# A change to a kernel

A Trainium2 kernel in raw Bass. Each change is traced through the code before it is run; then its result is given, and at the end why.

## The inputs

From the reference program:

~~~python
D_MODEL = 1024
BATCH = 1
SEQ = 256
DEPTH = 2
CHUNK = 64
Q_BLOCK = 128
EPS = 1e-6
HEAD_DIM = 64
FOX_HEADS = 8
FOX_W = FOX_HEADS * HEAD_DIM
SB_HEADS = 8
SB_W = SB_HEADS * HEAD_DIM
MLA_HEADS = 8
MLA_Q_RANK = 384
MLA_KV_RANK = 256
MLA_NOPE = 64
MLA_ROPE = 32
MLA_V = 64
MLA_W = MLA_HEADS * MLA_V
ROPE_BASE = 10000.0
N_BRANCH = 3
D_FF = -(-8 * D_MODEL // (3 * 256)) * 256
SPLIT_WIDTHS = (3 * FOX_W, FOX_HEADS, MLA_Q_RANK, MLA_KV_RANK, MLA_ROPE, 3 * SB_W, N_BRANCH * D_MODEL)
IN_WIDTH = int(sum(SPLIT_WIDTHS))
SPLIT_POINTS = [int(p) for p in np.cumsum(SPLIT_WIDTHS)[:-1]]
GRID_W = 64
CTX_LEN = 256
NEG_INF = -1e30
NA_HEADS = 8
NA_HEAD_DIM = 64
NA_WIDTH = NA_HEADS * NA_HEAD_DIM
NA_KH = 8
NA_KW = 16
SGU_GROUPS = 8
SGU_WIDTH = D_MODEL - NA_WIDTH
SGU_GROUP_DIM = SGU_WIDTH // SGU_GROUPS
SGU_CHUNK = 128
HYB_IN = 3 * NA_WIDTH + 2 * SGU_WIDTH
RET_HEADS = 8
RET_QK_DIM = D_MODEL // RET_HEADS
RET_V_DIM = 2 * RET_QK_DIM
RET_CHUNK = 128
D_FF_2 = 2816
def setup_inputs(seed=0):
    out = dict(first_inputs(seed))
    for name, value in second_inputs(seed + 1).items():
        if name != "x":
            out[name + "_2"] = value
    return out
def setup_inputs(seed=0):
    import zlib
    import numpy as np
    out = dict(_drawn_inputs(seed))
    spreads = {}
    factors = {'b_ada': 3.357,
     'g_mla_q': 8.0,
     'g_mla_kv': 4.997,
     'na_rpb_2': 27.712,
     'ffn_conv_b_2': 5.203,
     'sgu_b_2': 2.843}
    for name, (base, spread) in spreads.items():
        noise = np.random.default_rng([zlib.crc32(name.encode()), seed]).standard_normal(out[name].shape)
        drawn = base * np.exp(spread * noise) if base else spread * noise
        out[name] = __import__('jax').numpy.asarray(drawn.astype(out[name].dtype))
    for name, factor in factors.items():
        out[name] = (out[name] * factor).astype(out[name].dtype)
    return out
~~~

## The kernel

This version passes the check below. Parts that the changes do not touch are left out, as marked.

~~~python
from contextlib import ExitStack
import numpy as np
import concourse.bass as bass
from concourse import mybir
F32 = mybir.dt.float32
F32R = mybir.dt.float32r
BF16 = mybir.dt.bfloat16
I32 = mybir.dt.int32
ACT = mybir.ActivationFunctionType
ALU = mybir.AluOpType
AX = mybir.AxisListType
P = 128
# ... lines 13 to 18 left out
W = H * DH
WT = W // P
# ... lines 21 to 147 left out
        out += [gate[ends[b] * KD:ends[b + 1] * KD], stationary(i[n][l])]
    out += [stationary(i["w_out"][l])]
    g, u = stationary(i["w_ffn_gate"][l]), stationary(i["w_ffn_up"][l])
    for f in range(FT):
        out += [g[f * KD:f * KD + KD], u[f * KD:f * KD + KD]]
    out += [stationary(i["w_ffn_down"][l])]
    return panels(out)
def tape_block2(i, j):
    out = []
    if j == 0:
        q, k, v, su, sg = np.split(i["hyb_w_in_2"][0], 5, axis=1)
        out += [stationary(q), stationary(k), streaming(sg), stationary(su), streaming(v), stationary(i["hyb_w_out_2"][0])]
    else:
        w = i["ret_w_in_2"][0]
        q, k, v, g = np.split(w, [D, 2 * D, 2 * D + H * RV], axis=1)
        out += [stationary(q), stationary(k), streaming(v), stationary(g), stationary(i["ret_w_out_2"][0])]
    w, w_out = stationary(i["ffn_w_in_2"][j]), i["ffn_w_out_2"][j]
    for c, (first, last) in enumerate(parts_of(j)):
        for f in made_before(j, c):
            out += [w[f * KD:(f + 1) * KD], w[(FT + f) * KD:(FT + f + 1) * KD]]
        out += [stationary(w_out[first * P:last * P])]
    return panels(out)
def parts_of(j):
    return list(zip(CHUNKS_2[j][:-1], CHUNKS_2[j][1:]))
def made_before(j, c):
    ends = [0] + [min(last + 1, FT) for _, last in parts_of(j)]
    return range(ends[c], ends[c + 1])
def ada_tape(w):
    return w.T.reshape(-1, P, w.shape[0])
def bias_window(rpb):
    t = np.arange(T)
    row, col = t // GRID, t % GRID
    dr = row[None, :] - row[:, None] + RPB_H // 2
    dc = np.clip(col[None, :] - col[:, None], -(WIN - 1), WIN - 1) + RPB_W // 2
    return np.ascontiguousarray(rpb[:, dr, dc].reshape(H, 2, P, T).transpose(2, 1, 0, 3))
def feature_major(v):
    return np.asarray(v).reshape(-1, P).T
class Signal:
    def __init__(self, sem, per_layer):
        self.sem, self.per_layer = sem, per_layer
    def __call__(self, n, layer=0):
        assert 0 <= n < 2 * self.per_layer
        return self.sem, layer * self.per_layer + n + 1
def branch_at(i):
    b, rest = divmod(i - H - 2, H)
    return b if rest == 0 and 0 <= b < N_BRANCH else None
def order_block1():
    o = ["stat_mix", "fox_f"] + [f"fox_qk{f}" for f in range(2 * WT)] + ["fox_v0", "fox_v1"]
    o += [f"lat{f}" for f in range(KQ + KKV)] + ["k_rope", "k_swap"]
    o += [f"sb_qk{f}" for f in range(2 * WT)] + ["sb_v0", "sb_v1", "stat_q", "stat_kv"]
    o += [f"mla_q{f}" for f in range(WT)] + [f"q_{n}{f}" for n in ("rope", "swap") for f in range(2)]
    o += [f"mla_k{f}" for f in range(WT)] + ["mla_v0", "mla_v1"]
    for i in range(STEPS + 3):
        if i < STEPS:
            o += [f"score{i}", f"gate{i}"]
        if branch_at(i) is not None:
            o += [f"branch{branch_at(i)}_{f}" for f in range(KD)]
        if 1 <= i <= STEPS:
            o.append(f"keys{i - 1}")
        if 2 <= i < STEPS + 2:
            o.append(f"pv{i - 2}")
    o += [f"w_out{f}" for f in range(KD)] + ["stat_ffn"]
    for f in range(FT):
        o += [f"ffn_gate{f}", f"ffn_up{f}"]
    return o + [f"down{f}" for f in range(KD)]
def order_block2():
    def ffn(j):
        o = [f"norm{2 + 2 * j}"]
        for c in range(len(parts_of(j))):
            o += [f"conv{j}_{f}_{n}" for f in made_before(j, c) for n in range(2)]
# ... lines 218 to 224 stand in the diff
        n = i - 2
        if 0 <= n < 2 * H:
            o += [f"na_keys{2 * n + q}" for q in range(2)] if n < H else [f"na_keys{H + n}"]
        if i >= 3:
            o.append(f"na_pv{i - 3}")
    o += [f"out0_0_{f}" for f in range(KD)] + ["post0"] + ffn(0)
    o += ["norm3"] + [f"ret_qk{f}" for f in range(2 * H)] + [f"ret_v{c}_{b}" for c in range(4) for b in range(4)]
    o += [f"ret_g{f}" for f in range(RVT)]
    for i in range(H + 3):
        if i < H:
            o += [f"ret_score{i}_0", f"ret_score{i}_1"]
        if 0 <= i - 1 < H:
            o.append(f"ret_o{i - 1}")
        if 0 <= i - 2 < H:
            o.append(f"ret_mean{i - 2}")
        if 0 <= i - 3 < H:
            o.append(f"ret_var{i - 3}")
    return o + [f"out2_0_{f}" for f in range(KD)] + ["post2"] + ffn(1)
def two_blocks(nc, tape, ada_first_in, adas, consts, par1, cond_in, pos_in, x_in, par2_in, misc_in, ctx_in, bias_in,
               sgu_w_in, sgu_b_in, axial, dist_in, mask_in, out):
    n_panels = tape.shape[0]
    assert n_panels % RING == 0
    cat, n_const = columns(shape_constants())
    ORDER = order_block1()
    GROUP = {name: g for g, name in enumerate(ORDER)}
    ORDER2 = order_block2()
    GROUP2 = {name: g for g, name in enumerate(ORDER2)}
    with ExitStack() as ctx:
        def sb(name, *shape, dt=F32):
            return ctx.enter_context(nc.sbuf_tensor(name, [P, *shape], dt))
        def semaphore(name):
            return ctx.enter_context(nc.semaphore(name))
        def signal(name, per_layer):
            return Signal(semaphore(name), per_layer)
        with nc.sbuf_tensor("ring", [P, RING, PANEL], F32) as ring:
            pass
        ring_l = sb("ring_l", RING, PANEL, dt=F32R)
        ring_r = sb("ring_r", RING, PANEL, dt=F32R)
        x = sb("x", KD, T2)
        cst = sb("cst", n_const)
        par1_all = sb("par1_all", DEPTH, N_PAR1)
        par = sb("par", N_PAR1)
        ada_sums = sb("ada_sums", N_ADA, 2)
        mod = sb("mod", N_ADA, 2)
        gs_mix = sb("gs_mix", KD)
        gs_ffn = sb("gs_ffn", KD)
        rope_c = sb("rope_c", T)
        rope_s = sb("rope_s", T)
        par2 = sb("par2", DEPTH, N_PAR2)
        misc = sb("misc", N_MISC)
        gains = sb("gains", 4, 2, KD)
        ada_junk = sb("ada_junk", D, dt=BF16)
        ps = ctx.enter_context(nc.psum_tensor("ps", [P, BANKS, 512], F32))
        WORK = 26232
        with nc.sbuf_tensor("work", [P, WORK + (ADA_SLOTS + N_COND) * D], F32) as work:
            pass
        ALIGN = 8
        taken = [0]
        parts = [0]
        def shaped(v, shape):
            if len(shape) == 2:
                v = v.rearrange("p (a b) -> p a b", a=shape[0])
            if len(shape) == 3:
                v = v.rearrange("p (a b c) -> p a b c", a=shape[0], b=shape[1])
            return v
        def place(*shape):
            a = -(-taken[0] // ALIGN) * ALIGN
            taken[0] = a + int(np.prod(shape))
            assert taken[0] <= work.shape[1], taken[0]
            return a
# ... lines 295 to 368 left out
        branches_r, branches_l = u2_r, u2_l
        BASE2 = taken[0]
        na_qk = carve(2 * WT, T2)
        NA_V = place(4, W)
        na_v = at(NA_V, 4, W)
        sgu_w, sgu_b = carve(H, P), carve(WT, P)
        na_bias = carve(2, H, T)
        SGU = place(2 * WT, T2)
        sgu_in = at(SGU, 2 * WT, T2)
# ... lines 378 to 380 left out
        mix_t = carve(2, T2)
# ... lines 382 to 501 left out
        assert all(freed is x_ready for freed, _ in LAST_IN_BANK.values())
# ... lines 503 to 548 left out
        mix_whole = signal("mix_whole", WT)
        mix2_round = signal("mix2_round", WT)
        mix2_made = signal("mix2_made", WT)
# ... lines 552 to 595 left out
        for f in range(4):
            FREED2[f"sgu_g{f}"], FREED2[f"sgu_u{f}"] = (sgu_copied, f), (sgu_copied, 4 + f)
            FREED2[f"na_v{f}"], FREED2[f"mix{f}"] = (na_v_made, f), (mix_biased, f)
# ... lines 599 to 626 left out
        def gelu_part(c):
            b = (WT, WT + 2, 0, 2)[c]
            return sgu_in[:, b:b + 2, :].rearrange("p a b -> p (a b)")
# ... lines 630 to 637 left out
        READ, READ2 = {}, {}
# ... lines 639 to 666 left out
        def _(pe):
# ... lines 668 to 812 left out
                        pe.wait_ge(*stick_made(h, l))
                    cols = slice(h * DH, (h + 1) * DH)
                    pe.matmul(dst, lhsT=v[:, 0, cols], rhs=keys[:, s % 2, 0:T], start=True, stop=False)
                    pe.matmul(dst[:, P:T], lhsT=v[:, 1, cols], rhs=keys[:, s % 2, T:3 * P], start=False, stop=True)\
                        .then_inc(group_done.sem, 1)
                for i in range(STEPS + 3):
                    if i < STEPS:
                        score(i)
                        project(f"gate{i}", uk)
                    b = branch_at(i)
                    if b is not None:
                        pe.wait_ge(*y_made((b + 1) * H - 1, l))
                        for f in range(KD):
                            project(f"branch{b}_{f}", pairs(y_r, y_l, WT))
                    if 1 <= i <= STEPS:
                        by_keys(i - 1)
                    if 2 <= i < STEPS + 2:
                        weighted_values(i - 2)
                for f in range(KD):
                    project(f"w_out{f}", pairs(mix_r, mix_l, KD), (lambda k: mix_made(k, l)) if f == 0 else None)
                stat("stat_ffn", [(squared, KD + k, sq[:, k, :]) for k in range(KD)])
                for f in range(FT):
                    project(f"ffn_gate{f}", uk, (lambda k: u_made(KD + k, l)) if f == 0 else None)
                    project(f"ffn_up{f}", uk)
                for f in range(KD):
                    project(f"down{f}", pairs(hidden_r, hidden_l, FT), (lambda k: hidden_made(k, l)) if f == 0 else None)
                assert tile_at[0] == TILES_1
            base[0], tile_at[0] = DEPTH * PANELS_1, 0
            def open2(name):
                g = GROUP2[name]
                if g >= BANKS:
                    freed, n = FREED2[ORDER2[g - BANKS]]
                    pe.wait_ge(*freed(n))
                return bank2(name)
            def project2(name, moving, ready=None):
                n = moving[0][0].shape[-1]
                linear(open2(name)[:, 0:n], moving, ready).then_inc(group2_done.sem, 1)
                READ2[name] = tile_at[0] // TILES_PER_PANEL
            def stat2(name, sig, m, src, n):
                dst = open2(name)[:, 0:n]
                for k in range(KD):
                    pe.wait_ge(*sig(m * KD + k))
                    mm = pe.matmul(dst, lhsT=const("ones"), rhs=src[:, k, 0:n], start=(k == 0), stop=(k == KD - 1))
                mm.then_inc(group2_done.sem, 1)
            def values2(names):
                blocks = [pairs(u2_r, u2_l, KD, slice(b * P, (b + 1) * P)) for b in range(4)]
                for mm in stream([open2(n) for n in names], blocks):
                    mm.then_inc(group2_done.sem, 1)
                READ2[names[-1]] = tile_at[0] // TILES_PER_PANEL
            def feed_forward2(j):
                m = 2 + 2 * j
                n = T2 if j == 0 else T
                stat2(f"norm{m}", squared2, m, SQ_OF[m], n)
                uk = pairs(u2_r, u2_l, KD, slice(0, n))
                h_r, h_l = hidden2[j]
                slots = h_r.shape[1]
                for c, (first, last) in enumerate(parts_of(j)):
                    for f in made_before(j, c):
                        for half in range(2):
                            ready = (lambda k: u2_made((m - 1) * KD + k)) if f == half == 0 else None
                            project2(f"conv{j}_{f}_{half}", uk, ready)
                    for f in range(KD):
                        project2(f"out{1 + 2 * j}_{c}_{f}", [(h_r[:, k % slots, :], h_l[:, k % slots, :]) for k in range(first, last)],
                                 (lambda k: hidden2_made(j * FT + first + k)) if f == 0 else None)
                stat2(f"post{1 + 2 * j}", y2_squared, 1 + 2 * j, YSQ_OF[1 + 2 * j], n)
            stat2("norm0", squared2, 0, SQ_OF[0], T)
            stat2("norm1", squared2, 1, SQ_OF[1], T2)
            uk = pairs(u2_r, u2_l, KD)
            for f in range(2 * WT):
                project2(f"na_qk{f}", uk, (lambda k: u2_made(k)) if f == 0 else None)
# ... lines 883 to 889 stand in the diff
                dst = open2(f"mix{t}")
                for b in range(4):
                    for g in range(2):
                        c0 = (2 * t + g) * DH
# ... lines 894 to 899 stand in the diff
                if n == 0:
                    pe.wait_ge(*na_qk_made(2 * WT - 1))
                if n < H:
                    for q in range(2):
                        dst = open2(f"na_score{na_part(n, q)}")
                        pe.matmul(dst, lhsT=q_t[:, q * P:(q + 1) * P], rhs=k_t, start=True, stop=True)\
                            .then_inc(group2_done.sem, 1)
                    return
                dst = open2(f"na_score{na_part(n, 0)}")
                for q in range(2):
                    mm = pe.matmul(dst[:, q * T:(q + 1) * T], lhsT=q_t[:, T + q * P:T + (q + 1) * P], rhs=k_t[:, T:T2],
                                   start=True, stop=True)
                mm.then_inc(group2_done.sem, 1)
            def na_by_keys(n):
                for q in range(2):
                    pe.wait_ge(*na_probs_made(2 * n + q))
                    if q == 0 or n < H:
                        dst = open2(f"na_keys{na_part(n, q)}")
                    for k in range(4 if n < H else 2):
                        c = k * P if n < H else k * T + q * P
                        mm = pe.transpose(dst[:, c:c + P], na_probs[:, n % 3, q, k * P:(k + 1) * P], const("ident"))
                    if q == 1 or n < H:
                        mm.then_inc(group2_done.sem, 1)
            def na_values(n):
                h, r = n % H, slice(64 * (n % 2), 64 * (n % 2) + 64)
                dst = open2(f"na_pv{n}")[r, 0:T]
                pe.wait_ge(*na_keys_made(na_part(n, 1 if n < H else 0)))
                if n == 0:
                    pe.wait_ge(*na_v_made(3))
                ks = range(4) if n < H else range(2)
                for k in ks:
                    mm = pe.matmul(dst, lhsT=na_v[:, k if n < H else 2 + k, h * DH:(h + 1) * DH], rhs=na_keys[:, n % 2, k, :],
                                   start=(k == 0), stop=(k == ks[-1]))
                mm.then_inc(group2_done.sem, 1)
            for i in range(2 * H + 3):
                if i < 2 * H:
                    na_scores(i)
                if 0 <= i - 2 < 2 * H:
                    na_by_keys(i - 2)
                if i >= 3:
                    na_values(i - 3)
            pe.wait_ge(*na_y_made(2 * H - 1))
            pe.wait_ge(*mix2_made(WT - 1))
            for f in range(KD):
                project2(f"out0_0_{f}", pairs(branches_r, branches_l, KD))
            stat2("post0", y2_squared, 0, YSQ_OF[0], T2)
            feed_forward2(0)
            assert tile_at[0] == TILES_2[0]
            stat2("norm3", squared2, 3, SQ_OF[3], T2)
            for f in range(2 * H):
                project2(f"ret_qk{f}", pairs(u2_r, u2_l, KD, slice(0, T if f < H else T2)),
                         (lambda k: u2_made(2 * KD + k)) if f == 0 else None)
            for c in range(4):
                values2([f"ret_v{c}_{b}" for b in range(4)])
            for f in range(RVT):
                project2(f"ret_g{f}", pairs(u2_r, u2_l, KD, slice(0, T)))
            def ret_scores(h):
                for b in range(2):
                    dst = open2(f"ret_score{h}_{b}")
                    if h == b == 0:
                        pe.wait_ge(*rot_made(2 * H - 1))
                        pe.wait_ge(*rot_ctx(H - 1))
                    for k in range(2):
                        c0 = (2 * b + k) * P
                        mm = pe.matmul(dst[:, k * T:(k + 1) * T], lhsT=ret_k[:, h, c0:c0 + P], rhs=ret_q[:, h, :],
                                       start=True, stop=True)
                    mm.then_inc(group2_done.sem, 1)
            def ret_values(h):
                dst = open2(f"ret_o{h}")
                pe.wait_ge(*ret_decayed(2 * h + 1))
                if h == 0:
# ... lines 971 to 999 left out
        def _(act):
            base = [0]
            made = [RING]
            def round_panels(n):
                while made[0] < n:
# ... lines 1005 to 1008 left out
                    act.activation(ring_r[:, q % RING, :], ring[:, q % RING, :], ACT.Copy).then_inc(rounded, 1)
# ... lines 1010 to 1032 left out
            with act.Fori(0, DEPTH) as l:
# ... lines 1034 to 1044 left out
                def queries_keys(branch, dst):
                    for f in range(2 * WT):
                        act.wait_ge(*done(f"{branch}_qk{f}", l))
                        act.activation(dst[:, f, :], bank(f"{branch}_qk{f}")[:, 0:T], ACT.Copy,
# ... lines 1049 to 1076 left out
                for f in range(KQ + KKV):
                    act.wait_ge(*done(f"lat{f}", l))
                    act.activation(latent[:, f, :], bank(f"lat{f}")[:, 0:T], ACT.Copy).then_inc(lat_made.sem, 1)
# ... lines 1080 to 1087 left out
                for f in range(KQ + KKV):
                    act.wait_ge(*lat_norm(f, l))
                    act.activation(lat_r[:, f, :], latent[:, f, :], ACT.Copy).then_inc(lat_round.sem, 1)
                for n, dst in enumerate((mla_q, mla_k)):
                    for f in range(WT):
                        name = f"mla_{'qk'[n]}{f}"
                        act.wait_ge(*done(name, l))
                        act.activation(dst[:, f, :], bank(name)[:, 0:T], ACT.Copy).then_inc(nope_made.sem, 1)
# ... lines 1096 to 1118 left out
                def second_half(s):
                    b, h = divmod(s, H)
                    if b < 2:
                        act.wait_ge(*done(f"keys{s}", l))
                        act.activation(keys[:, s % 2, :], bank(f"keys{s}")[:, 0:3 * P], ACT.Copy)\
# ... lines 1124 to 1127 left out
                for i in range(STEPS + 3):
# ... lines 1129 to 1143 left out
                    if 2 <= i < STEPS + 2:
# ... lines 1145 to 1149 left out
                        act.activation(y_r[r, h // 2, :], bank(f"pv{i - 2}")[r, 0:T], ACT.Copy).then_inc(y_round.sem, 1)
                for f in range(KD):
                    act.wait_ge(*merged_made(KD + f, l))
                    act.activation(mix_r[:, f, :], merged[:, f, :], ACT.Copy).then_inc(mix_round.sem, 1)
# ... lines 1154 to 1159 left out
                def round_hidden(f):
                    act.wait_ge(*ffn_whole(f, l))
                    act.activation(hidden_r[:, f, :], ffn_h[:, f % 3, :], ACT.Copy).then_inc(hidden_round.sem, 1)
# ... lines 1163 to 1210 left out
            def outputs(m, c, n_parts, beside=None):
                for f in range(KD):
# ... lines 1213 to 1216 left out
                    if c == 0:
                        act.activation(Y_OF[m][:, f, :], src, ACT.Copy).then_inc(y2_copied.sem, 1)
# ... lines 1219 to 1228 left out
            def feed_forward2(j, beside):
# ... lines 1230 to 1237 left out
                            act.wait_ge(*conv_whole(j * FT + f - 2))
                        act.wait_ge(*done2(name))
                        act.activation(conv[:, half, f % 2, :], bank2(name)[:, 0:n], ACT.Identity,
                                       bias=par2_of(j, "conv_b", at, 1), scale=par2_of(j, "conv_w", 2 * FT + at, 1))\
                            .then_inc(conv_mid.sem, 1)
                        finished2(name)
                def gate_sigma(f):
                    g = j * FT + f
                    act.wait_ge(*conv_made(2 * g))
                    if f >= 2:
                        act.wait_ge(*conv_silu(g - 2))
                    sigmoid(conv[:, 2, f % 2, :], conv[:, 0, f % 2, :], conv_soft, g)
                def round_hidden(f):
                    g = j * FT + f
                    act.wait_ge(*conv_whole(g))
                    if f >= slots:
                        part = [c for c, (a, b) in enumerate(parts_of(j)) if a <= f - slots < b][0]
                        act.wait_ge(*done2(f"out{1 + 2 * j}_{part}_{KD - 1}"))
                    act.activation(h_r[:, f % slots, :], raw[:, f % 2, :], ACT.Copy).then_inc(hidden2_round.sem, 1)
                for c, (first, last) in enumerate(parts_of(j)):
                    for f in made_before(j, c):
                        beside(f)
                        mids(f)
                        gate_sigma(f)
                        if f >= 1:
                            round_hidden(f - 1)
                    if last == FT:
                        round_hidden(FT - 1)
                    outputs(1 + 2 * j, c, len(parts_of(j)))
            act.wait_ge(*x_ready(KD - 1, DEPTH))
            act.dma_start(x[:, :, T:T2], ctx_in).then_inc(loaded["ctx"], 16)
            act.dma_start(na_bias, bias_in).then_inc(loaded["na"], 16)
            act.dma_start(sgu_w, sgu_w_in).then_inc(loaded["na"], 16)
            act.dma_start(sgu_b, sgu_b_in).then_inc(loaded["na"], 16)
            act.dma_start(rope_c[:, :], axial[:, 0, :]).then_inc(loaded["axial"], 16)
            act.dma_start(rope_s[:, :], axial[:, 1, :]).then_inc(loaded["axial"], 16)
            norm_in(0, lambda k: x_ready(k, DEPTH), None)
            act.wait_ge(loaded["ctx"], 16)
            norm_in(1, lambda k: scaled2(k), 0)
            for f in range(2 * WT):
                act.wait_ge(*done2(f"na_qk{f}"))
                act.activation(na_qk[:, f, :], bank2(f"na_qk{f}"), ACT.Copy, scale=DH ** -0.5 if f < WT else 1.0)\
                    .then_inc(na_qk_made.sem, 1)
                finished2(f"na_qk{f}")
                load_ada2_pair(f)
            def gelu(c):
                part, t = gelu_part(c), sgu_t[:, c % 2, :]
                if c >= 2:
                    act.wait_ge(*gelu_made(c - 2))
                act.activation(t, part, ACT.Square).then_inc(gelu_sq.sem, 1)
                act.wait_ge(*gelu_in(c))
                act.activation(t, t, ACT.Exp, scale=-2.0 * (2.0 / np.pi) ** 0.5).then_inc(gelu_soft.sem, 1)
                act.wait_ge(*gelu_soft(3 * c))
                act.activation(t, t, ACT.Ln, bias=1.0).then_inc(gelu_soft.sem, 1)
                act.wait_ge(*gelu_soft(3 * c + 1))
                act.activation(t, t, ACT.Exp, scale=-1.0).then_inc(gelu_soft.sem, 1)
            for half, name in enumerate(("sgu_g", "sgu_u")):
                for f in range(4):
                    act.wait_ge(*done2(f"{name}{f}"))
                    act.activation(sgu_in[:, WT + f if half == 0 else f, :], bank2(f"{name}{f}"), ACT.Copy)\
                        .then_inc(sgu_copied.sem, 1)
                    finished2(f"{name}{f}")
                    if f % 2 == 1:
                        act.wait_ge(*sgu_copied(4 * half + f))
                        gelu(2 * half + f // 2)
                if half == 0:
                    for b in range(4):
                        act.wait_ge(*ln_steps(2 + b))
                        act.activation(sgu_t[:, b // 2, (b % 2) * W:(b % 2 + 1) * W], sgu_in[:, WT + b, :], ACT.Square,
                                       accum_out=ln_var[:, b:b + 1]).then_inc(ln_sq.sem, 1)
                    act.wait_ge(*ln_sq(3))
# ... lines 1309 to 1322 stand in the diff
                    if q == 0 or n < H:
                        part = na_part(n, q)
                        if n >= 3:
                            act.wait_ge(*done2(f"na_keys{na_part(n - 3, 1 if n - 3 < H else 0)}"))
                        act.wait_ge(*done2(f"na_score{part}"))
                        src = bank2(f"na_score{part}")
                        if n < H:
                            act.activation(p[:, q, T:T2], src[:, T:T2], ACT.Copy).then_inc(na_copied.sem, 1)
                        else:
                            act.activation(p[:, :, 0:T], src.rearrange("p (q k) -> p q k", q=2), ACT.Copy)\
                                .then_inc(na_copied.sem, 1)
                for q in range(2):
                    act.wait_ge(*na_max_made(na_part(n, q if n < H else 0)))
                    cols = slice(0, T2 if n < H else T)
                    act.activation(p[:, q, cols], p[:, q, cols], ACT.Exp, bias=na_max[:, n, q:q + 1],
                                   accum_out=na_sum[:, n, q:q + 1]).then_inc(na_exp.sem, 1)
            act.wait_ge(*mix2_made(WT - 1))
            for i in range(2 * H + 3):
                if i < 2 * H:
                    na_softmax(i)
                n = i - 2
                if 0 <= n < 2 * H:
                    for q in range(2 if n < H else 1):
                        name = f"na_keys{na_part(n, q)}"
                        act.wait_ge(*done2(name))
                        if n < H:
                            act.activation(na_keys[:, n % 2, :, q * P:(q + 1) * P],
                                           bank2(name).rearrange("p (k q) -> p k q", k=4), ACT.Copy).then_inc(na_keys_made.sem, 1)
                        else:
                            act.activation(na_keys[:, n % 2, 0:2, :], bank2(name).rearrange("p (k q) -> p k q", k=2), ACT.Copy)\
                                .then_inc(na_keys_made.sem, 1)
                if i >= 3:
                    n = i - 3
                    h, r = n % H, slice(64 * (n % 2), 64 * (n % 2) + 64)
                    act.wait_ge(*done2(f"na_pv{n}"))
                    act.activation(branches_r[r, h // 2, 0:T] if n < H else branches_r[r, h // 2, T:T2],
                                   bank2(f"na_pv{n}")[r, 0:T], ACT.Copy).then_inc(na_y_round.sem, 1)
            load_ada2_pair(2 * WT)
            outputs(0, 0, 1, lambda f: load_ada2_pair(2 * WT + f + 1) if 2 * WT + f + 1 < ADA_LATE // 2 else None)
            load_ada2_pair(ADA_LATE // 2)
            norm_in(2, lambda k: x2_made(k), 3)
            load_ada2_pair(ADA_LATE // 2 + 1)
            def beside(f):
                for t in ada2_beside(f):
                    load_ada2(t)
            feed_forward2(0, beside)
            act.wait_ge(*x2_made(2 * KD - 1))
            act.dma_start(ret_mask, mask_in).then_inc(loaded["mask"], 16)
            norm_in(3, lambda k: x2_made(KD + k), 0)
            act.wait_ge(*u2_made(3 * KD - 1))
            act.dma_start(ret_dist, dist_in).then_inc(loaded["dist"], 16)
            for f in range(2 * H):
                if f >= H:
                    act.wait_ge(*done2(f"ret_qk{f}"))
                    act.activation(ret_k[:, f - H, T:T2], bank2(f"ret_qk{f}")[:, T:T2], ACT.Copy).then_inc(rot_ctx.sem, 1)
                finished2(f"ret_qk{f}")
            for c in range(4):
                for b in range(4):
                    act.wait_ge(*done2(f"ret_v{c}_{b}"))
                    act.activation(ret_v[:, b, c * 512:(c + 1) * 512], bank2(f"ret_v{c}_{b}"), ACT.Copy)\
                        .then_inc(ret_v_made.sem, 1)
                    finished2(f"ret_v{c}_{b}")
            def decay_powers(h):
                act.wait_ge(loaded["dist"], 16)
                for d, dst in enumerate((decay[:, h % 2], decay_b)):
                    if d == 0 and h >= 2:
                        act.wait_ge(*ret_decayed(2 * (h - 2) + 1))
                    if d == 1 and h >= 1:
                        act.wait_ge(*decay_made(h - 1))
                    act.activation(dst, ret_dist[:, 4 * d:4 * d + 4, :], ACT.Exp,
                                   scale=misc_of("log_decay")[:, d * H + h:d * H + h + 1]).then_inc(decay_exp.sem, 1)
            decay_powers(0)
            for f in range(RVT):
                act.wait_ge(*done2(f"ret_g{f}"))
                act.activation(ret_g[:, f, :], bank2(f"ret_g{f}")[:, 0:T], ACT.Copy).then_inc(ret_g_made.sem, 1)
# ... lines 1398 to 1406 left out
            for i in range(H + 6):
                if i + 1 < H:
                    decay_powers(i + 1)
                if 0 <= i - 1 < H:
# ... lines 1411 to 1414 left out
                    act.activation(ret_o[:, h % 3], bank2(f"ret_o{h}").rearrange("p (a t) -> p a t", a=2), ACT.Copy)\
# ... lines 1416 to 1433 left out
                if 0 <= i - 5 < H:
                    h = i - 5
                    act.wait_ge(*ret_gated(h))
                    act.activation(gated_r[:, 2 * h:2 * h + 2, :], ret_g[:, 2 * h:2 * h + 2, :], ACT.Copy).then_inc(ret_round.sem, 1)
# ... lines 1438 to 1441 left out
        def _(dve):
            def rest(dst, whole, rounded_part):
                return dve.tensor_tensor(dst, whole, rounded_part.bitcast(F32), ALU.subtract)
# ... lines 1445 to 1489 left out
            with dve.Fori(0, DEPTH) as l:
# ... lines 1491 to 1559 left out
                for k in range(KQ + KKV):
                    dve.wait_ge(*lat_round(k, l))
                    rest(lat_l[:, k, :], latent[:, k, :], lat_r[:, k, :]).then_inc(lat_parted.sem, 1)
# ... lines 1563 to 1618 left out
                for i in range(STEPS + 3):
# ... lines 1620 to 1633 left out
                    if 2 <= i < STEPS + 2:
# ... lines 1635 to 1637 left out
                        rest(y_l[r, h // 2, :], bank(f"pv{i - 2}")[r, 0:T], y_r[r, h // 2, :]).then_inc(y_made.sem, 1)
# ... lines 1639 to 1643 left out
                for f in range(KD):
                    dve.wait_ge(*mix_round(f, l))
                    rest(mix_l[:, f, :], merged[:, f, :], mix_r[:, f, :]).then_inc(mix_made.sem, 1)
# ... lines 1647 to 1656 left out
                def hidden_rest(f):
                    dve.wait_ge(*hidden_round(f, l))
                    rest(hidden_l[:, f, :], ffn_h[:, f % 3, :], hidden_r[:, f, :]).then_inc(hidden_made.sem, 1)
# ... lines 1660 to 1738 left out
            def feed_forward2(j, beside):
# ... lines 1740 to 1758 left out
                    dve.wait_ge(*conv_soft(3 * g + 2))
                    dve.tensor_tensor(gate, gate, e, ALU.mult).then_inc(conv_silu.sem, 1)
                    dve.wait_ge(*conv_silu(g))
                    if f >= 2:
                        dve.wait_ge(*hidden2_round(g - 2))
                        dve.wait_ge(*hidden2_made(g - 2))
                    dve.tensor_tensor(raw[:, f % 2, :], gate, up, ALU.mult).then_inc(conv_whole.sem, 1)
                parted_at = [0]
                def rests(n):
                    while parted_at[0] < n:
                        f = parted_at[0]
                        parted_at[0] += 1
                        dve.wait_ge(*hidden2_round(j * FT + f))
                        rest(h_l[:, f % slots, :], raw[:, f % 2, :], h_r[:, f % slots, :]).then_inc(hidden2_made.sem, 1)
                for c, (first, last) in enumerate(parts_of(j)):
                    for f in made_before(j, c):
                        taps(f)
                        if f >= 1:
                            glu(f - 1)
                        rests(f - 1)
                        beside(f)
                    if last == FT:
                        rests(FT - 1)
                        glu(FT - 1)
                    rests(last)
                    if c > 0:
                        for f in range(KD):
                            name, y = f"out{1 + 2 * j}_{c}_{f}", Y_OF[1 + 2 * j][:, f, :]
                            dve.wait_ge(*done2(name))
                            dve.wait_ge(*(y2_copied(KD + f) if c == 1 else y2_added((c - 2) * KD + f)))
                            dve.tensor_tensor(y, y, bank2(name)[:, 0:n], ALU.add).then_inc(y2_added.sem, 1)
            dve.wait_ge(loaded["misc"], 16)
            dve.wait_ge(loaded["par2"], 16)
            dve.wait_ge(*x_ready(KD - 1, DEPTH))
            modulation2(0, 0, ADA_EARLY, 0)
            gain2(0, 0, 2)
            norm_in(0, None, None)
            norm_in(1, 0, 0)
            dve.wait_ge(loaded["na"], 16 * 3)
            for q in range(2):
                b = na_bias[:, q].rearrange("p h (k c) -> p (h k) c", c=GRID)
                dve.tensor_tensor(b, b, const("na_mask").unsqueeze(1).to_broadcast([P, H * ROWS, GRID]), ALU.add)\
                    .then_inc(bias_masked.sem, 1)
            def gelu(c):
                part, t = gelu_part(c), sgu_t[:, c % 2, :]
                dve.wait_ge(*gelu_sq(c))
                dve.tensor_scalar(t, t, 0.044715, 1.0, ALU.mult, ALU.add).then_inc(gelu_poly.sem, 1)
                dve.wait_ge(*gelu_poly(c))
                dve.tensor_tensor(t, t, part, ALU.mult).then_inc(gelu_in.sem, 1)
                dve.wait_ge(*gelu_soft(3 * c + 2))
                dve.tensor_tensor(part, part, t, ALU.mult).then_inc(gelu_made.sem, 1)
            ada2_pairs(0, 2 * WT)
            gelu(0)
            gelu(1)
            dve.wait_ge(*gelu_made(1))
            gating = sgu_in[:, WT:2 * WT, :]
            dve.tensor_reduce(ln_sum, gating, AX.X, ALU.add).then_inc(ln_steps.sem, 1)
            dve.wait_ge(*ln_steps(0))
            dve.tensor_scalar(ln_sum, ln_sum, 1.0 / W, None, ALU.mult).then_inc(ln_steps.sem, 1)
            dve.wait_ge(*ln_steps(1))
            for b in range(4):
                dve.tensor_scalar(gating[:, b, :], gating[:, b, :], ln_sum[:, b:b + 1], None, ALU.subtract)\
                    .then_inc(ln_steps.sem, 1)
            dve.wait_ge(*ln_root(1))
            for b in range(4):
                dve.tensor_scalar(gating[:, b, :], gating[:, b, :], ln_rstd[:, b:b + 1], None, ALU.mult)\
                    .then_inc(ln_made.sem, 1)
            gelu(2)
            gelu(3)
            for t in range(WT):
                dve.wait_ge(*done2(f"mix{t}"))
                dve.wait_ge(*gelu_made(3))
                s = mix_t[:, t % 2, :]
                if t >= 2:
                    dve.wait_ge(*mix2_made(t - 2))
                dve.tensor_tensor(s.rearrange("p (b q) -> p b q", b=4), bank2(f"mix{t}").rearrange("p (b q) -> p b q", b=4),
                                  sgu_b[:, t, :].unsqueeze(1).to_broadcast([P, 4, P]), ALU.add).then_inc(mix_biased.sem, 1)
                dve.wait_ge(*mix_biased(t))
                dve.tensor_tensor(s, s, sgu_in[:, t, :], ALU.mult).then_inc(mix_whole.sem, 1)
                dve.wait_ge(*mix2_round(t))
                rest(branches_l[:, WT + t, :], s, branches_r[:, WT + t, :]).then_inc(mix2_made.sem, 1)
            dve.wait_ge(*mix2_made(WT - 1))
            def na_softmax(n):
                p = na_probs[:, n % 3]
                if n >= 3:
                    dve.wait_ge(*done2(f"na_keys{na_part(n - 3, 1 if n - 3 < H else 0)}"))
                if n == 0:
                    dve.wait_ge(*bias_masked(1))
                for q in range(2 if n < H else 1):
                    part = na_part(n, q)
                    dve.wait_ge(*na_copied(part))
                    if n < H:
                        dve.wait_ge(*done2(f"na_score{part}"))
                        dve.tensor_tensor(p[:, q, 0:T], bank2(f"na_score{part}")[:, 0:T], na_bias[:, q, n, :], ALU.add)\
                            .then_inc(na_biased.sem, 1)
                        dve.wait_ge(*na_biased(2 * n + q))
                        dve.tensor_reduce(na_max[:, n, q:q + 1], p[:, q, :], AX.X, ALU.max, negate=True)\
                            .then_inc(na_max_made.sem, 1)
                    else:
                        dve.tensor_reduce(na_max[:, n, :], p[:, :, 0:T], AX.X, ALU.max, negate=True)\
                            .then_inc(na_max_made.sem, 1)
            def na_normalise(n):
                p = na_probs[:, n % 3]
                cols = slice(0, T2 if n < H else T)
                dve.wait_ge(*na_exp(2 * n + 1))
                dve.reciprocal(na_recip[:, n, :], na_sum[:, n, :]).then_inc(na_recips.sem, 1)
                dve.wait_ge(*na_recips(n))
                for q in range(2):
                    dve.tensor_scalar(p[:, q, cols], p[:, q, cols], na_recip[:, n, q:q + 1], None, ALU.mult)\
                        .then_inc(na_probs_made.sem, 1)
            for i in range(2 * H + 3):
                if i < 2 * H:
                    na_softmax(i)
                    na_normalise(i)
                if i >= 3:
                    n = i - 3
                    h, r = n % H, slice(64 * (n % 2), 64 * (n % 2) + 64)
                    cols = slice(0, T) if n < H else slice(T, T2)
                    dve.wait_ge(*na_y_round(n))
                    rest(branches_l[r, h // 2, cols], bank2(f"na_pv{n}")[r, 0:T], branches_r[r, h // 2, cols])\
                        .then_inc(na_y_made.sem, 1)
            ada2_pairs(2 * WT, ADA_LATE // 2)
            dve.wait_ge(*ada2_made(ada2_last(ADA_LATE - 1)))
            modulation2(0, ADA_EARLY, N_ADA, 3)
            gain2(0, 1, 5)
            gain2(0, 2, 7)
            gain2(0, 3, 9)
            norm_out(0, 1)
            norm_in(2, 2, 3)
            ada2_pairs(ADA_LATE // 2, (ADA_LATE + ADA2_BEFORE) // 2)
            def beside(f):
                for t in ada2_beside(f):
                    ada2(t)
            feed_forward2(0, beside)
            norm_out(1, 3)
            dve.wait_ge(*y2_scaled(2 * KD - 1))
            dve.wait_ge(*ada2_made(ada2_last(ADA_LATE + N_ADA - 1)))
            modulation2(1, 0, N_ADA, 0)
            for n in range(4):
                gain2(1, n, 2 + 2 * n)
            norm_in(3, 0, 0)
            dve.wait_ge(loaded["axial"], 32)
            for f in range(2 * H):
                name = f"ret_qk{f}"
                a, b = ret_t[:, 2 * (f % 4), :], ret_t[:, 2 * (f % 4) + 1, :]
                dve.wait_ge(*done2(name))
                if f >= 4:
                    dve.wait_ge(*rot_made(f - 4))
                if f >= H:
                    dve.wait_ge(*rot_ctx(f - H))
                dve.tensor_tensor(a, bank2(name)[:, 0:T], rope_c[:, :], ALU.mult)
                for to, of in ((slice(0, 64), slice(64, P)), (slice(64, P), slice(0, 64))):
                    r = dve.tensor_tensor(b[to, :], bank2(name)[of, 0:T], rope_s[of, :], ALU.mult)
                r.then_inc(rot_mul.sem, 1)
                dve.wait_ge(*rot_mul(f))
# ... lines 1914 to 1929 left out
            for i in range(H + 6):
# ... lines 1931 to 1960 left out
                if 0 <= i - 5 < H:
                    h = i - 5
                    dve.wait_ge(*ret_round(h))
                    for k in range(2 * h, 2 * h + 2):
                        rest(gated_l[k], ret_g[:, k, :], gated_r[:, k, :]).then_inc(ret_parted.sem, 1)
# ... lines 1966 to 2019 left out
~~~

## The check

Each version is built for the chip and then run in the instruction-level simulator with its race detector on. The run must end, and the outputs must be finite and agree with the reference within bounds. A version can fail by a data race, a semaphore race, a deadlock, NaN or inf, wrong values, a read of memory that it has not written, or a refusal by the build. The simulator fills memory that was never written with NaN and refuses most reads of bytes that still belong to an earlier tile.

## Change 1, to the kernel above

~~~diff
--- before.py
+++ after.py
@@ -218,7 +218,7 @@
             o += [f"out{1 + 2 * j}_{c}_{f}" for f in range(KD)]
         return o + [f"post{1 + 2 * j}"]
     o = ["norm0", "norm1"] + [f"na_qk{f}" for f in range(2 * WT)] + [f"sgu_g{b}" for b in range(4)]
-    o += [f"sgu_u{f}" for f in range(WT)] + [f"na_v{b}" for b in range(4)] + [f"mix{t}" for t in range(WT)]
+    o += [f"sgu_u{f}" for f in range(WT)] + [f"mix{t}" for t in range(WT)] + [f"na_v{b}" for b in range(4)]
     for i in range(2 * H + 3):
         if i < 2 * H:
             o += [f"na_score{2 * i + q}" for q in range(2)] if i < H else [f"na_score{H + i}"]
@@ -883,7 +883,6 @@
             values2([f"sgu_g{b}" for b in range(4)])
             for f in range(WT):
                 project2(f"sgu_u{f}", uk)
-            values2([f"na_v{b}" for b in range(4)])
             pe.wait_ge(*ln_made(3))
             pe.wait_ge(loaded["na"], 16 * 3)
             for t in range(WT):
@@ -894,6 +893,7 @@
                         mm = pe.matmul(dst[64 * g:64 * g + 64, b * P:(b + 1) * P], lhsT=sgu_in[:, WT + b, c0:c0 + DH],
                                        rhs=sgu_w[:, 2 * t + g, :], start=True, stop=True)
                 mm.then_inc(group2_done.sem, 1)
+            values2([f"na_v{b}" for b in range(4)])
             def na_scores(n):
                 h, r = n % H, slice(64 * (n % 2), 64 * (n % 2) + 64)
                 q_t, k_t = na_qk[r, h // 2, :], na_qk[r, WT + h // 2, :]
@@ -1309,14 +1309,14 @@
                     act.activation(ln_rstd, ln_var, ACT.Ln, scale=1.0 / W, bias=const("eps")).then_inc(ln_root.sem, 1)
                     act.wait_ge(*ln_root(0))
                     act.activation(ln_rstd, ln_rstd, ACT.Exp, scale=-0.5).then_inc(ln_root.sem, 1)
+            for t in range(WT):
+                act.wait_ge(*mix_whole(t))
+                act.activation(branches_r[:, WT + t, :], mix_t[:, t % 2, :], ACT.Copy).then_inc(mix2_round.sem, 1)
             act.wait_ge(*gelu_made(3))
             for b in range(4):
                 act.wait_ge(*done2(f"na_v{b}"))
                 act.activation(na_v[:, b, :], bank2(f"na_v{b}"), ACT.Copy).then_inc(na_v_made.sem, 1)
                 finished2(f"na_v{b}")
-            for t in range(WT):
-                act.wait_ge(*mix_whole(t))
-                act.activation(branches_r[:, WT + t, :], mix_t[:, t % 2, :], ACT.Copy).then_inc(mix2_round.sem, 1)
             def na_softmax(n):
                 p = na_probs[:, n % 3]
                 for q in range(2):
~~~

### Trace

1. Hunks, in order.
- `order_block2`: `mix0..3` now precede `na_v0..3`, so their group numbers and PSUM banks change.
- PE, first hunk: `values2([f"na_v{b}" ...])` is removed from before the mix matmuls. It reads `u2_r`, `u2_l` and ring weights.
- PE, second hunk: the same call is inserted after the mix loop and before `na_scores`.
- ACT: the four `mix2_round` copies into `branches_r[:, WT + t, :]` move ahead of `wait_ge(*gelu_made(3))` and the `na_v` copies.

2. Group numbers. norm0 and norm1 are 0 and 1, na_qk 2..9, sgu_g 10..13, sgu_u 14..17, mix 18..21, na_v 22..25, and the first na_score is 26. Two emission sequences (ORDER2, PE) have to agree. PE emits sgu_u, mix, na_v and then scores, which matches ORDER2, so each `group2_done` increment still belongs to its name.

3. Are banks released properly? With 8 banks, `open2("mix0")`, group 18, waits for the release of group 10: `sgu_copied` of sgu_g0. mix3, group 21, waits on sgu_g3. na_v0..3 (22..25) wait on sgu_u0..3, `(sgu_copied, 4 + f)`. na_score 26..29 wait on `(mix_biased, 0..3)`, and groups 30..33 on `na_v_made`. mix_biased comes from the DVE instruction that reads the mix bank, and `na_v_made` from the ACT copy that reads the na_v bank. Every reuse follows the last printed reader.

4. Does the tape order still fit? `tape_block2` lists `streaming(sg), stationary(su), streaming(v)`, then the output weights. The mix matmuls take `sgu_in` and `sgu_w`, with no tape tiles, so su is still followed by v. Tile positions hold.

5. Can the reordering deadlock? PE's mix waits on `ln_made(3)`, which DVE makes after `ln_root(1)`; ACT issues that in half 0, before the sgu_u copies. DVE's mix needs `done2(mix{t})` and `gelu_made(3)`, neither of which needs na_v. ACT's `mix_whole(t)` comes from that DVE loop. For t = 2, DVE overwrites `mix_t[:, 0]` after `mix2_made(0)`, which follows `mix2_round(0)`. The na_v weight panels were already needed before any `finished2("na_v...")`; the body of `finished2` is left out. The printed waits form no cycle.

6. The waits around the moved ACT block. It loses the earlier `gelu_made(3)`, but DVE waits on that before producing `mix_whole`, so nothing is lost there. It also loses all four `act.wait_ge(*done2(f"na_v{b}"))`, which stood ahead of the rounding copies. What did they protect?

7. The destination is `branches_r`, and the printed line is `branches_r, branches_l = u2_r, u2_l`. So `branches_r[:, WT + t, :]` is `u2_r[:, 4 + t, :]`. The moved `values2` builds `pairs(u2_r, u2_l, KD, slice(b * P, (b + 1) * P))` for b = 0..3. KD = 1024/128 = 8, so na_v reads tiles 0..7 of both buffers, tiles 4..7 across all 512 columns.

8. By hand, t = 0: PE finishes mix0 and increments `group2_done`; DVE adds the bias, multiplies and increments `mix_whole`; ACT writes `u2_r[:, 4, :]` and increments `mix2_round`; DVE's `rest` writes `u2_l[:, 4, :]`. Meanwhile PE runs mix1..3 and goes on to na_v. Is there a wait either way? `open2("na_v0..3")` waits on `sgu_copied(4..7)`, releases that precede the mix products. Nothing makes ACT or DVE wait for `done2(na_v...)` before these writes, and PE has no wait on `mix2_made` until `mix2_made(WT - 1)` ahead of out0_0. Middle t = 2 and last t = 3 (tiles 6 and 7) are the same.

9. Before the change, the ACT waits on all four na_v completions ordered the reads first, and DVE's `rest` inherited that through `mix2_round`. Both orderings vanish with the change, which also puts PE's `na_v` reads behind the mix matmuls that DVE waits for. The Trainium skill's architecture page says that engines run in parallel and synchronise only through semaphores, so PE's program order restrains neither ACT nor DVE.

10. Ranking. The conflict of PE reads with ACT and DVE writes on `u2_r` and `u2_l` tiles 4..7 is unordered on every schedule. The race detector should meet it first. Wrong na_v values are a possible consequence: tiles 4..7 could hold gated products instead of normalised input. Banks, tape and deadlock checks closed. The forecast is a data race.

Verdict before the run: it fails with a data race (chance of passing: 3 in 100).

### Result

The version failed with a data race.

~~~text
RaceCondition: Single-core race (core 0)
WRITE(part9) without proper synchronization with prior op READ(part9) which is PE instruction #7764, but this WRITE is only synchronized with PE instructions through #7690.
Prior Instruction I-5505 :  PE Matmult out=[dt.float32@ps_set+3072:[[4096, 128], [1, 512]]] in=[dt.float32r@ring_r_set+4096:[[7168, 128], [1, 512]], dt.float32r@part9_set+2048:[[4096, 128], [1, 128]]] start_tensor_calc=False stop_tensor_calc=False tile_size=(128, 128) tile_position=(0, 0) 
Current Instruction I-14306 : ACT Activation wait:S[mix_whole]>=1 out=[dt.float32r@part9_set+2048:[[4096, 128], [1, 512]]] in=[dt.float32@work_set+24696:[[31352, 128], [1, 512]], 0, 1, 0] func=ActivationFunctionType.Copy  update:S[mix2_round]++1
~~~

## Trying a fix

Steps 7 to 9 found it. `part9_set+2048` is `u2_r` tile 4; `ps_set+3072` is bank 6, group 22, `na_v0`. PE #7764 belongs to that prior read; the write, waiting on `mix_whole` at 1 (t = 0), reaches only #7690. ACT needs `done2("na_v3")`.

~~~diff
--- before.py
+++ after.py
@@ -1310,4 +1310,5 @@
                     act.wait_ge(*ln_root(0))
                     act.activation(ln_rstd, ln_rstd, ACT.Exp, scale=-0.5).then_inc(ln_root.sem, 1)
+            act.wait_ge(*done2("na_v3"))
             for t in range(WT):
                 act.wait_ge(*mix_whole(t))
~~~

PE finishes in order, so the `na_v3` count covers every read of tiles 4..7; DVE's `rest` inherits it through `mix2_round`. Deadlock is the new risk: `na_v` waits only for `sgu_copied(4..7)` and weight panels, likely rounded by `finished2("sgu_u3")`, none behind the new wait. DVE at t = 2 merely waits until PE passes `na_v`. Left-out panel code leaves a small doubt. Chance of passing: 93 in 100.

The patched version passed the check.

The pass confirms that waiting for `done2("na_v3")` closes the race without deadlock; the patched version was not run on a chip. It cures the fault: the `na_v3` count covers every `na_v` read of tiles 4..7. It gives up overlap of the rounding copies with na_v. The forecast's "DVE at t = 2 merely waits" is false: DVE already waits at t = 0, in `dve.wait_ge(*mix2_round(t))`. The panel rounding was guessed from left-out lines.

## Why change 1 failed

Rule, from the architecture page of the Trainium skill: engines run in parallel and only semaphores order them. In the kernel before change 1, `u2_r` was protected twice: by the four `act.wait_ge(*done2(f"na_v{b}"))` ahead of the copies, whose order DVE's `rest` into `u2_l` inherited through `mix2_round`, and by PE running `na_v` ahead of mix, so that DVE's wait for `done2(f"mix{t}")` covered the `na_v` reads and ACT had this through `mix_whole`; change 1 took both away. A chip would be exposed too: na_v could read gated products, depending on timing (not run).

The trace in hindsight. The trace's forecast was right. Steps 7 and 8 decided it: the alias `branches_r, branches_l = u2_r, u2_l`, then the t = 0 walk, which names the very pair in the message.

The message confirms the `u2_r` race. The DVE write to `u2_l` is the same missing order by the code, but was not reported. In the patched version `rest` still follows `mix2_round`, which now follows the na_v wait.

Step 5's deadlock check leaned partly on the omitted body of `finished2`. The first run stopped on the race and could not settle it; the patched version, with PE's new order kept, ran to its end.

To carry over. When an instruction moves ahead of another block on the same engine, list the waits in the block it overtakes. For each, check whether it ordered another engine's reads or writes of the memory that the moved instruction touches, under every name of that memory, and whether some other wait still does.
